# A change to a kernel

A Trainium2 kernel in Tile. Each change is traced through the code before it is run; then its result is given, and at the end why.

## The reference

~~~python
import numpy as np
def setup_inputs():
    batch, seq_len, vocab = 8, 1024, 8192
    logits = np.random.randn(batch, seq_len, vocab).astype(np.float32)
    labels = np.random.randint(0, vocab, (batch, seq_len)).astype(np.int32)
    return {
        "logits": logits,
        "labels": labels,
    }
def reference(logits: np.ndarray, labels: np.ndarray) -> np.ndarray:
    logits_max = np.max(logits, axis=-1, keepdims=True)
    exp_logits = np.exp(logits - logits_max)
    softmax = exp_logits / np.sum(exp_logits, axis=-1, keepdims=True)
    batch, seq_len, vocab = logits.shape
    one_hot = np.zeros_like(logits)
    batch_idx = np.arange(batch)[:, None]
    seq_idx = np.arange(seq_len)[None, :]
    one_hot[batch_idx, seq_idx, labels] = 1.0
    return (softmax - one_hot).astype(np.float32)
import numpy as _np_drawn
_drawn = setup_inputs
def setup_inputs():
    _np_drawn.random.seed(115843249)
    return _drawn()
~~~

## The kernel

This version passes the check below.

~~~python
from contextlib import ExitStack
import concourse.bass as bass
import concourse.tile as tile
from concourse import mybir
from concourse._compat import with_exitstack
P = 128
G = 2
SLOTS = 3
LOADS = "rrrrr" + "m" * 21 + "rrrrrr"
STORES = "rrrrrrrrrrrrrrrrrrrrrrrrrrrrrrrr"
@with_exitstack
def kernel_body(
    ctx: ExitStack,
    tc: tile.TileContext,
    logits: bass.AP,
    labels: bass.AP,
    out: bass.AP,
):
    nc = tc.nc
    fp32 = mybir.dt.float32
    i32 = mybir.dt.int32
    i16 = mybir.dt.int16
    Act = mybir.ActivationFunctionType
    Alu = mybir.AluOpType
    x_nv = logits.flatten_outer_dims()
    o_nv = out.flatten_outer_dims()
    N, V = x_nv.shape
    T = N // P
    B = T // G
    lab_bp = labels.rearrange("a b -> (a b)").rearrange("(b q) -> b q", q=G * P)
    x_b = x_nv.rearrange("(b p j) v -> b p j v", p=P, j=G)
    o_b = o_nv.rearrange("(b p j) v -> b p j v", p=P, j=G)
    const = ctx.enter_context(tc.tile_pool(name="const", bufs=1))
    psum = ctx.enter_context(tc.tile_pool(name="psum", bufs=1, space=bass.MemoryType.PSUM))
    X = const.tile([P, SLOTS, G, V], fp32)
    lab_raw = const.tile([B, G * P], labels.dtype)
    lab_f = const.tile([B, G, P], fp32)
    ident = const.tile([B, B], fp32)
    lab = const.tile([P, G, B], fp32)
    m, s, r = (const.tile([P, T], fp32, name=n) for n in ("m", "s", "r"))
    iota = psum.tile([P, V], i16)
    lab_ps = iota[:].bitcast(fp32)[:, :T].rearrange("p (j b) -> p j b", j=G)
    with tc.tile_critical():
        sem = tc.alloc_semaphore
        got = [[sem(f"got{i}{q}") for q in range(3)] for i in range(SLOTS)]
        put = [[sem(f"put{i}{q}") for q in range(2)] for i in range(SLOTS)]
        lab_got, dve, act, pe, pool = (sem(n) for n in ("lab_got", "dve", "act", "pe", "pool"))
        count = {}
        def run(engine, waits, counter, method, **operands):
            waits = list(dict.fromkeys(waits))
            for w in waits[:-1]:
                engine.wait_ge(*w)
            instruction = getattr(engine, method)(**operands)
            for w in waits[-1:]:
                instruction._wait_ge(*w)
            step = 16 if method == "dma_start" else 1
            instruction.then_inc(counter, step)
            count[counter.name] = count.get(counter.name, 0) + step
            return counter, count[counter.name]
        w_raw = run(nc.scalar, [], lab_got, "dma_start", out=lab_raw[:], in_=lab_bp)
        w = run(nc.gpsimd, [], pool, "memset", ap=ident[:], constant=0.0)
        w_ident = run(
            nc.gpsimd, [w], pool, "affine_select",
            out=ident[:], in_=ident[:], compare_op=Alu.not_equal, fill=1.0,
            base=0, pattern=[[-1, B]], channel_multiplier=1,
        )
        made = X[:, SLOTS - 1, G - 1, :].bitcast(i16)[:, :V]
        w_made = run(
            nc.gpsimd, [], pool, "iota", out=made, pattern=[[1, V]], base=0, channel_multiplier=0
        )
        step = mybir.dt.size(labels.dtype) // 4
        lab32 = lab_raw[:].bitcast(i32).rearrange("b (p j s) -> b j p s", j=G, s=step)
        w_lab = run(nc.vector, [w_raw], dve, "tensor_copy", out=lab_f[:], in_=lab32[:, :, :, 0])
        for j in range(G):
            w = run(
                nc.tensor, [w_ident, w_lab], pe, "transpose",
                out=lab_ps[:, j, :], in_=lab_f[:, j, :], identity=ident[:],
            )
        w_turned = run(nc.vector, [w], dve, "tensor_copy", out=lab[:], in_=lab_ps)
        w_iota = run(
            nc.vector, [w_turned, w_made], dve, "tensor_scalar",
            out=iota[:].bitcast(i32), in0=made.bitcast(i32), scalar1=0, scalar2=None, op0=Alu.bitwise_or,
        )
        every, rows = slice(0, P), slice(0, G)
        PIECES = {
            "r": [(every, slice(j, j + 1)) for j in range(G)],
            "m": [(slice(0, P, 2), slice(j, j + 1)) for j in range(G)] + [(slice(1, P, 2), rows)],
        }
        def meets(a, b):
            sets = [[set(range(*d.indices(n))) for d, n in zip(p, (P, G))] for p in (a, b)]
            return all(x & y for x, y in zip(*sets))
        loaded, stored, finished = {}, {}, []
        last_made = [((every, slice(G - 1, G)), w_iota)]
        def load(b):
            loaded[b] = []
            before = stored.get(b - SLOTS, last_made if b == SLOTS - 1 else [])
            for q, piece in enumerate(PIECES[LOADS[b]]):
                ps, js = piece
                free = [w for other, w in before if meets(piece, other)]
                w = run(
                    nc.sync, free, got[b % SLOTS][q], "dma_start",
                    out=X[ps, b % SLOTS, js, :], in_=x_b[b, ps, js, :],
                )
                loaded[b].append((piece, w))
        def store(t):
            b, j = divmod(t, G)
            stored.setdefault(b, [])
            for q, piece in enumerate(PIECES[STORES[b]]):
                ps, js = piece
                if js.stop != j + 1:
                    continue
                w = run(
                    nc.scalar, [finished[t]], put[b % SLOTS][q], "dma_start",
                    out=o_b[b, ps, js, :], in_=X[ps, b % SLOTS, js, :],
                )
                stored[b].append((piece, w))
        def row(t):
            return X[:, t // G % SLOTS, t % G, :]
        def row_max(t):
            b, j = divmod(t, G)
            arrived = [w for piece, w in loaded[b] if meets(piece, (every, slice(j, j + 1)))]
            return run(
                nc.vector, arrived, dve, "tensor_reduce",
                out=m[:, t : t + 1], in_=row(t), axis=mybir.AxisListType.X, op=Alu.max, negate=True,
            )
        load(0)
        w_max = row_max(0)
        for t in range(T):
            x = row(t)
            label = lab[:, t % G, t // G : t // G + 1]
            w = run(
                nc.scalar, [w_max], act, "activation",
                out=x, in_=x, func=Act.Exp, bias=m[:, t : t + 1], scale=1.0, accum_out=s[:, t : t + 1],
            )
            w_sum = run(nc.vector, [w], dve, "reciprocal", out=r[:, t : t + 1], in_=s[:, t : t + 1])
            if t + 1 < T:
                if (t + 1) % G == 0:
                    load((t + 1) // G)
                w_max = row_max(t + 1)
            if t > 0:
                store(t - 1)
            n = 1 if t + 1 < T else 2
            cols = [slice(i * V // n, (i + 1) * V // n) for i in range(n)]
            scaled = [
                run(
                    nc.scalar, [w_sum], act, "activation",
                    out=x[:, c], in_=x[:, c], func=Act.Copy, bias=0.0, scale=r[:, t : t + 1],
                )
                for c in cols
            ]
            for c, w in zip(cols, scaled):
                w = run(
                    nc.vector, [w], dve, "scalar_tensor_tensor",
                    out=x[:, c], in0=iota[:, c], scalar=label, in1=x[:, c],
                    op0=Alu.is_equal, op1=Alu.subtract, reverse1=True,
                )
            finished.append(w)
        store(T - 1)
        for b in range(B - SLOTS, B):
            for _, w in stored[b]:
                nc.scalar.wait_ge(*w)
_INS = ['logits', 'labels']
_OUTS = [((8, 1024, 8192), 'float32')]
def kernel(**inputs):
    import numpy as _np
    import concourse.bacc as _bacc
    import concourse.tile as _tile
    from concourse import mybir as _mybir
    from concourse.bass_utils import run_bass_kernel_spmd as _run
    nc = _bacc.Bacc("TRN2", target_bir_lowering=False, num_devices=1)
    arrays, args = {}, []
    for name in _INS:
        a = _np.ascontiguousarray(inputs[name])
        if a.dtype.kind in "iu":
            a = a.astype(_np.int64)
        arrays[f"in_{name}_dram"] = a
        args.append(nc.dram_tensor(f"in_{name}_dram", a.shape, _mybir.dt.from_np(a.dtype), kind="ExternalInput").ap())
    for i, (shape, dtype) in enumerate(_OUTS):
        dt = _mybir.dt.from_np(_np.dtype(dtype))
        args.append(nc.dram_tensor(f"out_{i}_dram", shape, dt, kind="ExternalOutput").ap())
    with _tile.TileContext(nc) as tc:
        kernel_body(tc, *args)
    r = _run(nc, [arrays], core_ids=[0])
    got = tuple(r.results[0][f"out_{i}_dram"] for i in range(len(_OUTS)))
    return got[0]
~~~

## The check

Each version is built for the chip and then run in the instruction-level simulator with its race detector on. The run must end, and the outputs must be finite and agree with the reference within bounds. A version can fail by a data race, a semaphore race, a deadlock, NaN or inf, wrong values, a read of memory that it has not written, or a refusal by the build. The simulator fills memory that was never written with NaN and refuses most reads of bytes that still belong to an earlier tile. Tile gives a tile its slot at its first write; tiles of one tag take their slots in the order in which the code first writes them, while other ready work may be reordered; a deadlock over slots is found when the kernel is built.

## Change 1, to the kernel above

~~~diff
--- before.py
+++ after.py
@@ -7,7 +7,6 @@
 G = 2
 SLOTS = 3
 LOADS = "rrrrr" + "m" * 21 + "rrrrrr"
-STORES = "rrrrrrrrrrrrrrrrrrrrrrrrrrrrrrrr"
 @with_exitstack
 def kernel_body(
     ctx: ExitStack,
@@ -102,18 +101,14 @@
                     out=X[ps, b % SLOTS, js, :], in_=x_b[b, ps, js, :],
                 )
                 loaded[b].append((piece, w))
-        def store(t):
+        def store(t, w, c=slice(0, V)):
             b, j = divmod(t, G)
-            stored.setdefault(b, [])
-            for q, piece in enumerate(PIECES[STORES[b]]):
-                ps, js = piece
-                if js.stop != j + 1:
-                    continue
-                w = run(
-                    nc.scalar, [finished[t]], put[b % SLOTS][q], "dma_start",
-                    out=o_b[b, ps, js, :], in_=X[ps, b % SLOTS, js, :],
-                )
-                stored[b].append((piece, w))
+            piece = (every, slice(j, j + 1))
+            w = run(
+                nc.scalar, [w], put[b % SLOTS][j], "dma_start",
+                out=o_b[b, :, j, c], in_=X[:, b % SLOTS, j, c],
+            )
+            stored.setdefault(b, []).append((piece, w))
         def row(t):
             return X[:, t // G % SLOTS, t % G, :]
         def row_max(t):
@@ -138,8 +133,8 @@
                     load((t + 1) // G)
                 w_max = row_max(t + 1)
             if t > 0:
-                store(t - 1)
-            n = 1 if t + 1 < T else 2
+                store(t - 1, finished[t - 1])
+            n = 1 if t + 1 < T else 4
             cols = [slice(i * V // n, (i + 1) * V // n) for i in range(n)]
             scaled = [
                 run(
@@ -148,17 +143,18 @@
                 )
                 for c in cols
             ]
-            for c, w in zip(cols, scaled):
+            for i, (c, w) in enumerate(zip(cols, scaled)):
                 w = run(
                     nc.vector, [w], dve, "scalar_tensor_tensor",
                     out=x[:, c], in0=iota[:, c], scalar=label, in1=x[:, c],
                     op0=Alu.is_equal, op1=Alu.subtract, reverse1=True,
                 )
+                if n > 1 and i % 2 == 1:
+                    store(t, w, slice(cols[i - 1].start, c.stop))
             finished.append(w)
-        store(T - 1)
-        for b in range(B - SLOTS, B):
-            for _, w in stored[b]:
-                nc.scalar.wait_ge(*w)
+        last = {w[0].name: w for b in range(B - SLOTS, B) for _, w in stored[b]}
+        for w in last.values():
+            nc.scalar.wait_ge(*w)
 _INS = ['logits', 'labels']
 _OUTS = [((8, 1024, 8192), 'float32')]
 def kernel(**inputs):
~~~

### Trace

1. The diff in order.
   - `STORES` is removed; it was all `r`.
   - `store(t)` becomes `store(t, w, c)`. It issues one DMA on `nc.scalar` from `X[:, b % SLOTS, j, c]` to `o_b[b, :, j, c]`, counts on `put[b % SLOTS][j]`, and appends a whole-row `piece` to `stored[b]`.
   - The call for row t-1 passes `finished[t - 1]`.
   - `n` for the last row rises from 2 to 4, touching `scaled`, slices of `iota` in PSUM, and the counters `act` and `dve`.
   - The vector loop now stores after odd pieces of the last row.
   - The closing waits pass through the dictionary `last`, keyed by semaphore name.

2. Sizes: N = 8192, V = 8192, T = 64, B = 32. `LOADS` has 5 + 21 + 6 = 32 letters, so block 31 is `r`. No tile changes size and no semaphore is added.

3. Does the rewritten store keep the old pieces and semaphores? The `r` list holds `(every, slice(j, j + 1))` for j = 0, 1, so q was j and `js.stop != j + 1` selected that piece. Row 0 still uses `put[0][0]`, row 1 `put[0][1]`, row 2 `put[1][0]`. The integer index j drops a size-1 dimension on both sides: `[128, 8192]` to `[128, 8192]`. `row` already indexes `X` that way. Partitions remain dimension 0 of the SBUF operand. Nothing else used `STORES`.

4. Do loads still wait for the stores of their slot? `before = stored.get(b - SLOTS, ...)`. At b = 3, `stored[0]` must hold rows 0 and 1. `load(3)` is issued in trip t = 5; `store(1)` was issued in trip 2. It waits on `put[0][0]` >= 16 and `put[0][1]` >= 16, one for each row piece. A middle trip, b = 10 (`m`), slot 1: `stored[7]` has two entries. The even-partition pieces each meet their row's entry; the odd-partition piece meets both and takes both waits. `load(31)` in trip t = 61 finds `stored[28]` with rows 56 and 57, stored in trips 57 and 58. Block 31 is the only one with three entries, and no load reads that list.

5. `dve` counts. Setup gives 3 and `row_max(0)` gives 4. Trip t makes the reciprocal 5 + 3t, the next maximum 6 + 3t, and the final operation 7 + 3t. Trip 0 ends at 7, trip 30 at 97, trip 62 at 193. In trip 63 the reciprocal is 194, there is no maximum, and the four pieces are 195, 196, 197 and 198. `act`: trip 63's exponential is 127 and the copies are 128 to 131. Each vector piece waits for its own copy's number.

6. Are the new column pieces right? `cols` is 0:2048, 2048:4096, 4096:6144, 6144:8192. At i = 1 the store takes `slice(0, 4096)`; at i = 3 it takes `slice(4096, 8192)`. Together they cover row 63 once. For t < 63, n is 1, the `n > 1` test is false, and the row is stored in the next trip through `finished`. Row 62 goes out in trip 63 with wait 193. No row is missed or stored twice.

7. Can the first half store read data not yet written? It waits for `dve` >= 196, the operation on 2048:4096; 0:2048 is number 195. Only vector instructions increment `dve`, and the Trainium skill's PSUM page says VectorE's queue is strict FIFO and engine-attached updates fire on instruction completion. So 196 implies both 195 and 196 completed. The second waits for 198 and covers 197 and 198 likewise.

8. Does something write bytes while the first half store reads them? Vector operations 197 and 198 write columns 4096 to 8191 of slot 1, j = 1, outside the columns read. Copies 128 to 131 include writes to the first half, but those two preceded operations 195 and 196 through the `act` waits. No load follows block 31. The two DRAM destinations occupy disjoint columns of the same rows.

9. Operand rules for the quarters. `iota[:, c]` is int16, 4096 bytes per quarter, starting at bytes 0, 4096, 8192 and 12288, all element aligned. It is the operation's one PSUM tensor input; `x[:, c]` and `label` are in SBUF, as is the output. TensorE finished with PSUM in setup and ScalarE never touches it, so no bank has two users here.

10. Deadlock on the scalar queue? In trip 63 it holds the exponential, store of row 62 (needs 193), four copies (need 194), then stores needing 196 and 198. Those vector operations need `act` values from copies already ahead of the stores. No cycle forms.

11. Two DMAs in flight on one semaphore: both halves of row 63 increment `put[1][1]` with no wait between. Could a wait be met by the wrong one? The Trainium skill's DMA page warns that such sharing makes an intermediate threshold ambiguous. Blocks 1, 4, ..., 31 are eleven; rows of blocks 1 to 28 bring it to 160, the halves to 176 and 192. A wait for 176 would be ambiguous. `last` is filled in issue order, so key `put[1][1]` ends with 192, which needs every increment from both DMAs.

12. Is an older wait on `put[1][1]` exposed? `load(31)` waits for 160, which is the total through block 28. The halves depend on row 63's exponential, which depends on its maximum, which depends on that load. Their increments come after that wait is passed.

13. Does the dictionary drop a needed wait? Block 29 uses slot 2 (both at 160), block 30 slot 0 (both at 176), block 31 slot 1 (`put[1][0]` at 176, `put[1][1]` at 192). Six distinct names, each with its highest value. Only the 176 entry of the shared semaphore goes away.

14. Names: inside `store`, `w` is local, so the caller's `w` remains operation 198 for `finished.append(w)`. `w[0].name` is the key that `run` already uses.

15. Weighing: no fault was followed to a failure. The riskiest new access is the pair of half-row DMAs sharing `put[1][1]`; it is closed by `last = {w[0].name: w ...}`, which leaves only the complete total of 192. The residual doubt is how the detector treats two unordered increments met by one full wait. The forecast is a pass.

Verdict before the run: it passes the check (chance of passing: 90 in 100).

### Result

The version passed the check. It also gave the right result on a Trainium2 chip.

## Why change 1 passed

A near version failed with a semaphore race:

~~~text
SemaphoreRace: Activation (I-631) waits for semaphore $112 put11 >= 176, which can be met by Activation (I-621) (incremented it to 176) and also by Activation (I-624) (incremented it to 192): on hardware the wait may pass after either.
~~~

From that version to this one:

~~~diff
--- before.py
+++ after.py
@@ -153,7 +153,7 @@
                     store(t, w, slice(cols[i - 1].start, c.stop))
             finished.append(w)
-        for b in range(B - SLOTS, B):
-            for _, w in stored[b]:
-                nc.scalar.wait_ge(*w)
+        last = {w[0].name: w for b in range(B - SLOTS, B) for _, w in stored[b]}
+        for w in last.values():
+            nc.scalar.wait_ge(*w)
 _INS = ['logits', 'labels']
 _OUTS = [((8, 1024, 8192), 'float32')]
~~~

The easiest place to break is the last row. With `n` at 4, `store` is called twice for row 63, and both DMAs increment `put[1][1]` (`put11`) with no wait between them. Ten earlier stores bring it to 160; the halves bring it to 176 and then 192.

The near version keeps `for _, w in stored[b]`, so it emits a wait for each half. Its message names the first: `put11 >= 176`, which I-621 "(incremented it to 176)" or I-624 "(incremented it to 192)" can meet. These are likely the two half-row stores. The rule, from the message, is that a wait must not be satisfiable by different unordered increments. The Trainium skill's DMA page gives the ground: up to 16 engines post their +1 independently, so two DMAs in flight can fill an intermediate count together.

`last = {w[0].name: w ...}` keeps one entry per semaphore, the latest, so only 192 remains, and that needs every increment of both. The older wait for 160, in `load(31)`, is passed before either half can be issued, since row 63's maximum needs that load.

The stored data is ordered too: the halves wait for `dve` 196 and 198, behind all pieces they read. The near version on a chip is not run; there the wait for 192 still followed.

The trace in hindsight. The forecast was right. Steps 11 to 13 decided it: they recount 160, 176 and 192, call a wait for 176 ambiguous, and show that the dictionary drops exactly that one of seven entries, leaving six names.

The recount agrees elsewhere: `dve` 193 at the end of trip 62, then 194 and 195 to 198; `act` 127 and 128 to 131.



The doubt in step 15, two unordered increments met by one full wait, is settled for the simulator's detector by the pass. The chip result is a separate run and was also right.

To carry over. When a change splits one DMA into several that share a semaphore without a wait between them, list every wait on that semaphore and check that none asks for a value between the count before the first and the full total after the last.
